# Transformer layer with differential and dilated attention and a squared-ReLU MLP

A Trainium2 kernel in raw Bass, and a series of changes to it. Each change is traced through the code, then its result is given.

The kernel computes one layer for 256 tokens: projections, attention over 16 heads, output projection, norm, a squared-ReLU MLP and a second norm. Each fp32 weight tile is loaded by the sync queue into a raw buffer, rounded by ScalarE into a `_hi` tile, and its remainder is formed by VectorE in a `_lo` tile. TensorE then adds three products per tile (hi·hi, hi·lo, lo·hi). The MLP's second matmul walks 64 weight pairs in four passes; pair q normally lives in one of two halves of `w_hi`/`w_lo`, sums go to `low_ps` or `high_ps`, and the final pairs run as a tail ordered by output bank. Counting semaphores such as `plain_rounded`, `plain_split`, `plain_used` and `hid_summed` order the engines.

## The inputs

The reference program's inputs, by name, type and shape:

~~~text
x: float32 [1, 256, 2048]
w_in: float32 [1, 2048, 6144]
lambda_q1: float32 [1, 64]
lambda_k1: float32 [1, 64]
lambda_q2: float32 [1, 64]
lambda_k2: float32 [1, 64]
subln_g: float32 [1, 128]
w_out: float32 [1, 2048, 2048]
ln1_g: float32 [1, 2048]
ln1_b: float32 [1, 2048]
w_ff1: float32 [1, 2048, 8192]
w_ff2: float32 [1, 8192, 2048]
ln2_g: float32 [1, 2048]
ln2_b: float32 [1, 2048]
~~~

## The kernel

This version passes the check below. Parts that the changes do not touch are left out, as marked.

~~~python
import concourse.bass as bass
import numpy as np
from concourse import mybir
P = 128
F32 = mybir.dt.float32
F32R = mybir.dt.float32r
ALU = mybir.AluOpType
ACT = mybir.ActivationFunctionType
AX = mybir.AxisListType
SEQ, D_MODEL, D_FF, HEAD_DIM = 256, 2048, 8192, 128
TT = SEQ // P
HEADS = D_MODEL // HEAD_DIM
N_DIFF = HEADS // 2
HALF_DIM = HEAD_DIM // 2
KT = D_MODEL // P
KT_FF = D_FF // P
NC = 512
CHUNKS = D_MODEL // NC
CHUNKS_FF = D_FF // NC
KU = 2
SLOTS = 4
UPH = KT // KU
GROUPS = 4
PER_GROUP = HEADS // GROUPS
IN_CHUNKS = 3 * GROUPS
U_OUT = UPH * IN_CHUNKS
U_FF1 = U_OUT + UPH * CHUNKS
TPC = NC // P
WARM_UP = 10
SPARE = 2
BY_TOK = SLOTS + SPARE
PIECES = [(tt, c) for tt in range(TT) for c in range(CHUNKS)]
OUT_ORDER = ([(n, k) for n in range(2) for k in range(UPH - 2)]
             + [(n, k) for k in (UPH - 2, UPH - 1) for n in range(2)]
             + [(n, k) for n in range(2, CHUNKS) for k in range(UPH)])
OUT_END = [OUT_ORDER.index((n, UPH - 1)) + 1 for n in range(CHUNKS)]
SCORE_AT = [24 * (h // 4) + 22 + (6 if h < HEADS - 4 else 3) * (h % 4) for h in range(HEADS)]
STEP = [3 if h < HEADS - 4 else 2 for h in range(HEADS)]
PROBS_AT = [SCORE_AT[h] + STEP[h] for h in range(HEADS)]
VALUES_AT = [SCORE_AT[h] + 2 * STEP[h] for h in range(HEADS)]
OUTPUT_AT = [SCORE_AT[h] + 3 * STEP[h] for h in range(N_DIFF)]
KQ = 4
X_AT = [4 * UPH + 2 * k for k in range(UPH)]
IN_PLAN = []
for group in range(GROUPS):
    pairs = [(which, group, half) for half in range(2) for which in range(2)]
    IN_PLAN += [(2, group, 0)] + pairs if group == 0 else pairs + [(2, group, 0)]
IN_UNITS = [(c, k) for c, (which, group, half) in enumerate(IN_PLAN)
            for k in range(UPH if which == 2 else KT // KQ)]
CHUNK_END = [max(u for u, (c, k) in enumerate(IN_UNITS) if c == i) for i in range(len(IN_PLAN))]
ROPE_CHUNK = [i for i, (which, group, half) in enumerate(IN_PLAN) if which < 2]
VALUE_CHUNK = [i for i, (which, group, half) in enumerate(IN_PLAN) if which == 2]
ROPE_AFTER = [CHUNK_END[i] for i in ROPE_CHUNK]
VALUES_AFTER = [CHUNK_END[i] for i in VALUE_CHUNK]
FF_PARTS = ((0, 7), (7, 16))
HID_AT = [2 * 2 * TPC * (c - (0 if c < FF_PARTS[0][1] else FF_PARTS[0][1])) for c in range(CHUNKS_FF)]
HALF = D_MODEL // 2
FF1_PART = UPH * FF_PARTS[0][1]
PASSES = [(part, half) for part in range(2) for half in range(2)]
PAIRS = [(p, t) for p, (part, half) in enumerate(PASSES)
         for t in range(TPC * FF_PARTS[part][0], TPC * FF_PARTS[part][1], 2)]
PASS_START = [min(q for q, (of, t) in enumerate(PAIRS) if of == p) for p in range(len(PASSES))]
PASS_END = [max(q for q, (of, t) in enumerate(PAIRS) if of == p) + 1 for p in range(len(PASSES))]
PART_END = PASS_END[1]
PAIR_SLOT = [q % 3 if q < PART_END else (1, 0, 2)[(q - PART_END) % 3] for q in range(len(PAIRS))]
PAIR_LAP = [PAIR_SLOT[:q].count(PAIR_SLOT[q]) + 1 for q in range(len(PAIRS))]
TAIL = 3
LAST_PIECES = [(0, slice(0, 1024)), (0, slice(1024, 2048)), (1, slice(0, 512)),
               (1, slice(512, 1024)), (1, slice(1024, 1536)), (1, slice(1536, 1792)),
               (1, slice(1792, 2048))]
LAMBDA_INIT = 0.8 - 0.6
EPS = 1e-5
ALPHA = 2.0 ** 0.25
NEG = -1e30
ROPE_THETA = 10000.0
DILATION_CONFIGS = ((128, 1), (512, 4), (2048, 16))
KEYS = P + SEQ
T_ID = 0
T_ROPE_A = T_ID + P
T_ROPE_B = T_ROPE_A + 2 * SEQ
T_MASK_A = T_ROPE_B + 2 * SEQ
T_MASK_B = T_MASK_A + KEYS
T_COLS = T_MASK_B + KEYS
def constant_table():
    table = np.zeros((P, T_COLS), np.float32)
    table[:, T_ID:T_ID + P] = np.eye(P, dtype=np.float32)
    for at, dim in ((T_ROPE_A, HALF_DIM), (T_ROPE_B, HEAD_DIM)):
        exponent = np.arange(0, dim, 2, dtype=np.float32) / np.float32(dim)
        inverse = np.float32(1.0) / np.power(np.float32(ROPE_THETA), exponent)
        angle = (np.arange(SEQ, dtype=np.float32)[:, None] * inverse[None, :]).astype(np.float32)
        cos, sin = np.cos(angle), np.sin(angle)
        for n, whole in enumerate((np.concatenate([cos, cos], 1), np.concatenate([-sin, sin], 1))):
            table[:, at + n * SEQ:at + (n + 1) * SEQ] = np.tile(whole.T, (P // dim, 1))
# ... lines 94 to 98 left out
    for at, added in ((T_MASK_A, np.where(causal, 0.0, NEG)),
                      (T_MASK_B, np.where(count > 0, np.log(np.maximum(count, 1)), NEG))):
        table[:, at:at + P] = added[:P, :P]
        table[:, at + P:at + KEYS] = added[P:, :]
    return table
def keys_of(tt):
    return slice(0, P) if tt == 0 else slice(P, KEYS)
def hybrid_layer(nc, x, x_turned, w_in, lq1, lk1, lq2, lk2, subln_g, w_out, ln1_g, ln1_b, w_ff1, w_ff2,
                 ln2_g, ln2_b, table, out):
    base = -(-nc.sbuf_base // 64) * 64
    KB = 1024
    def at(name, shape, dtype, offset):
        return nc.alloc_sbuf_tensor_at(name, shape, dtype, offset=base + offset)
    w_raw = at("w_raw", [P, SLOTS, KU * NC], F32, 0)
    w_hi = at("w_hi", [P, SLOTS, KU * NC], F32R, 16 * KB)
# ... lines 114 to 119 left out
    x1T = at("x1T", [P, KT, 2, SEQ], F32R, X0)
    x1T_hi, x1T_lo = x1T[:, :, 0, :], x1T[:, :, 1, :]
    H0 = X0 + 32 * KB
    hid = at("hid", [P, 96 * KB // 4], F32R, H0)
    zeros = at("zeros", [P, P], F32, H0)
    ln2_gb = at("ln2_gb", [P, 2, D_MODEL], F32, H0)
    mixT_hi = at("mixT_hi", [P, HEADS, SEQ], F32R, H0)
    mixT_lo = at("mixT_lo", [P, HEADS, SEQ], F32R, H0 + 16 * KB)
    xT = at("xT", [P, KT, 2, SEQ], F32R, H0 + 32 * KB)
    xT_hi, xT_lo = xT[:, :, 0, :], xT[:, :, 1, :]
    ln1_gb = at("ln1_gb", [P, 2, D_MODEL], F32, H0 + 64 * KB)
    side_hi = at("side_hi", [P, SLOTS, KU * NC], F32R, H0 + 32 * KB)
    side_lo = at("side_lo", [P, SLOTS, KU * NC], F32R, H0 + 48 * KB)
    side_raw = at("side_raw", [P, SLOTS, KU * NC], F32, H0 + 80 * KB)
    A0 = H0 + 80 * KB
    tables = at("tables", [P, T_COLS - P], F32, A0)
    qk_sum = at("qk_sum", [P, 2, SEQ], F32, A0 + 8 * KB)
    qk_rot = at("qk_rot", [P, 2, SEQ], F32, A0 + 10 * KB)
    qk_cos = at("qk_cos", [P, 2, SEQ], F32, A0 + 12 * KB)
    scores = at("scores", [P, 2, KEYS], F32, A0 + 19 * KB)
    qT = at("qT", [P, 2, PER_GROUP, SEQ], F32, X0)
    kT = at("kT", [P, 2, PER_GROUP, SEQ], F32, X0 + 8 * KB)
    v_sb = at("v_sb", [P, TT, NC], F32, X0 + 16 * KB)
    probs = at("probs", [P, 2, KEYS], F32, X0 + 20 * KB)
    x_raw = at("x_raw", [P, KT, SEQ], F32, A0 + 24 * KB)
    y1 = at("y1", [P, TT, D_MODEL], F32, A0 + 24 * KB)
    E0 = H0 + 120 * KB
    last_lo = at("last_lo", [P, 4 * NC], F32R, E0)
    last_hi = at("last_hi", [P, 4 * NC], F32R, H0 + 96 * KB)
    more_raw = [at("more_raw0", [P, 4 * NC], F32, H0 + 86 * KB),
                at("more_raw1", [P, 4 * NC], F32, X0 + 12 * KB)]
    final_probs = at("final_probs", [P, KEYS], F32, 48 * KB)
    probsT = at("probsT", [P, KEYS], F32, 48 * KB + 1536)
    o_sb = at("o_sb", [P, TT, P], F32, 48 * KB + 3072)
    squares = at("squares", [P, TT, P], F32, A0 + 22 * KB)
    def part(first, n):
        return small[:, first:first + n]
    neg_max, row_sum = part(0, 4), part(4, 4)
    inv_sums = [part(8, 4), part(100, 4)]
    diff_scale, sum_sq, o_scale = part(12, 2), part(14, 2), part(16, 2)
    mean_sq, root = part(18, 2), part(20, 2)
    minus_half, subln = part(22, 2), part(24, 1)
    subln_scaled, neg_lam, lam_sum, lam_exp = part(25, 1), part(26, 1), part(28, 2), part(30, 2)
    mean_var, inv_std, var_eps = part(32, 4), part(36, 2), part(38, 2)
    eps_sum = part(42, 2)
    stats = part(48, TT * CHUNKS * 6)
    lam_in = at("lam_in", [P, 4, HALF_DIM], F32, A0 + 23 * KB)
    lam_prod = at("lam_prod", [P, 2, HALF_DIM], F32, H0 + 64 * KB)
    spare_out_hi = at("spare_out_hi", [P, SPARE, KU * NC], F32R, X0 + 16 * KB)
    spare_lo = at("spare_lo", [P, SPARE, KU * NC], F32R, X0 + 24 * KB)
    def bank(name, first, count):
        return nc.alloc_psum_tensor(name, [P, count, NC], F32)
    low_ps, high_ps = bank("low_ps", 0, 2 * TT), bank("high_ps", 4, 2 * TT)
    proj_ps = [low_ps[:, 0:TT, :], low_ps[:, TT:2 * TT, :]]
    acc_ps = proj_ps[0]
    scores_ps = high_ps[:, 0:2, :]
    turn_ps, out_ps = high_ps[:, 2:3, :], high_ps[:, 3:4, :]
    piece_ps = [scores_ps[:, 0, :], scores_ps[:, 1, :], turn_ps[:, 0, :], out_ps[:, 0, :]]
    sems = {}
    def sem(name):
        sems[name] = nc.alloc_semaphore(name)
        return sems[name]
    w_loaded = [sem(f"w_loaded{s}") for s in range(SLOTS)]
    side_loaded = [sem(f"side_loaded{s}") for s in range(SLOTS)]
# ... lines 184 to 212 left out
    pair_loaded = [sem(f"pair_loaded{s}") for s in range(3)]
    plain_rounded, plain_split, plain_used = sem("plain_rounded"), sem("plain_split"), sem("plain_used")
    y2_summed, tail_done, tail_summed = sem("y2_summed"), sem("tail_done"), sem("tail_summed")
    y2_stats, y2_ready, stored = sem("y2_stats"), sem("y2_ready"), sem("stored")
    x_d = x.rearrange("b (t p) d -> p (b t) d", p=P)
    out_d = out.rearrange("b (t p) d -> p (b t) d", p=P)
    def by_unit(w):
        return w.rearrange("l (u k p) (c n) -> p (l u) k c n", k=KU, p=P, n=NC)
    w_qk_d = w_in.rearrange("l (u k p) (c n) -> p (l u) k c n", k=KQ, p=P, n=2 * P)
    w_in_d, w_out_d, w_ff1_d = by_unit(w_in), by_unit(w_out), by_unit(w_ff1)
    w_ff2_d = w_ff2.rearrange("l (t p) (h n) -> p (l t) h n", p=P, n=HALF)
    def ff1_raw(n):
        u = U_FF1 + n
        return (n % SLOTS, u // SLOTS) if n < FF1_PART else ((n + 2) % SLOTS, u // SLOTS)
    def banks_of(i):
        return low_ps if i % 2 else high_ps
    def hid_block(c, b, low):
        first = (HID_AT[c] + (2 * TPC if low else 0) + b) * P
        return hid[:, first:first + P]
    def hid_part(c, low):
        first = (HID_AT[c] + (2 * TPC if low else 0)) * P
        return hid[:, first:first + 2 * TPC * P]
    def pair_raw(q):
        s = PAIR_SLOT[q]
        if s == 2:
            return more_raw[PASSES[PAIRS[q][0]][0]][:, :]
        return w_raw[:, 2 * s:2 * s + 2, :].rearrange("p s n -> p (s n)")
    def plain_home(q):
        if q == len(PAIRS) - 1:
            return last_hi[:, :], last_lo[:, :]
        where = slice(2 * (q % 2), 2 * (q % 2) + 2)
        return (w_hi[:, where, :].rearrange("p s n -> p (s n)"),
                w_lo[:, where, :].rearrange("p s n -> p (s n)"))
    def sums_of(p):
        return high_ps if p in (1, 2) else low_ps
    def maps_of(h):
        return 2 if h < N_DIFF else 1
    def in_chunk(i):
        g, part = i // 3, i % 3
        return 6 * (g // 2) + 2 * part + g % 2
    def load_chunk_unit(sp, w, u, row, chunk, slot, back=SLOTS):
        if u >= SLOTS:
            sp.wait_ge(w_split, u - (back - 1))
        dst = w_raw[:, slot, :].rearrange("p (k n) -> p k n", k=KU)
        sp.dma_start(dst, w[:, row, :, chunk, :]).then_inc(w_loaded[slot], 16)
    def load_in_unit(sp, u):
        c, k = IN_UNITS[u]
        which, group, half = IN_PLAN[c]
        chunk = in_chunk(3 * group + which)
        if which == 2:
            load_chunk_unit(sp, w_in_d, u, k, chunk, u % SLOTS)
            return
        sp.wait_ge(w_split, u - (SLOTS - 1))
        sp.dma_start(w_raw[:, u % SLOTS, :].rearrange("p (k n) -> p k n", k=KQ),
                     w_qk_d[:, k, :, 2 * chunk + half, :]).then_inc(w_loaded[u % SLOTS], 16)
    def sync_program(sp):
        for k in range(UPH):
            pair = slice(KU * k, KU * (k + 1))
            sp.dma_start(x_raw[:, pair, :], x_turned[:, pair, :]).then_inc(x_loaded[k], 16)
            if k < SLOTS:
                for kk, loaded in enumerate((half_loaded[k], w_loaded[k])):
# ... lines 274 to 293 left out
        for i in range(1, FF_PARTS[0][1]):
            for k in range(UPH):
                load_chunk_unit(sp, w_ff1_d, UPH * i + (U_FF1 + k), k, i, k % SLOTS)
        for q in range(PART_END):
            load_pair(sp, q)
        for i in range(*FF_PARTS[1]):
            for k in range(UPH):
                load_late_unit(sp, i, k)
        for q in range(PART_END, len(PAIRS)):
            load_pair(sp, q)
            if q == PASS_START[3] + 12:
                sp.wait_ge(plain_used, PASS_END[2] + 2)
                for n, v in enumerate((ln2_g, ln2_b)):
                    sp.dma_start(ln2_gb[:, n, :], v.partition_broadcast(P).rearrange(
                        "p l d -> p (l d)")).then_inc(gb2_loaded, 16)
        for i, (tt, cols) in enumerate(LAST_PIECES):
            sp.wait_ge(y2_ready, i + 1)
            sp.dma_start(out_d[:, tt, cols], y1[:, tt, cols]).then_inc(stored, 16)
        sp.wait_ge(stored, 16 * len(LAST_PIECES))
    def load_late_unit(sp, i, k):
        n = UPH * i + k
        if n < FF1_PART + SLOTS:
            sp.wait_ge(plain_split, PART_END - (1 if n < FF1_PART + 2 else 0))
        else:
            sp.wait_ge(w_split, U_FF1 + n - (SLOTS - 1))
# ... lines 319 to 321 left out
    def load_pair(sp, q):
        p, t = PAIRS[q]
        part, half = PASSES[p]
        first = q - (PART_END if part else 0)
        if first < 2:
            sp.wait_ge(w_split, U_FF1 + UPH * FF_PARTS[part][1] - 2 + 2 * first)
        elif first == 2:
            sp.wait_ge(w_used, U_FF1 + (UPH * CHUNKS_FF if part else UPH))
        else:
# ... lines 331 to 334 left out
    def tensor_program(pe):
        def warm_up(count):
            for _ in range(count):
                pe.matmul(proj_ps[1][:, 0, 0:P], zeros[:, :], zeros[:, :], start=True, stop=True)
# ... lines 339 to 348 left out
        def half_products(k, home, left_hi, left_lo, acc, cols, kts, tt):
            right_hi, right_lo, slot = home
            toks = slice(tt * P, (tt + 1) * P)
            for kk in range(KU):
# ... lines 353 to 359 left out
                ins = pe.matmul(acc[:, tt, 0:cols], lo[:, toks], right_hi[:, slot, w],
                                start=False, stop=(t == kts - 1))
            return ins
        def products(u, k, left_hi, left_lo, acc, cols, kts, free=None, tok_done=None, tts=(0, 1),
                     home=None):
# ... lines 365 to 368 left out
            for tt in tts:
# ... lines 370 to 374 left out
                if tt == TT - 1:
                    ins.then_inc(w_used, 1)
                elif tok_done is not None and KU * (k + 1) == kts:
                    ins.then_inc(tok_done, 1)
        def tok_by_tok(unit, first, count, inside=None):
            for tt in range(TT):
                for k in range(first, first + count):
                    unit(k, tts=(tt,))
                    if inside and (tt, k) in inside:
                        inside[tt, k]()
# ... lines 385 to 419 left out
        def turn_output(h):
            pe.wait_ge(o_ready, h + 1)
            for tt in range(TT):
                ins = pe.transpose(out_ps[:, 0, SEQ + tt * P:SEQ + (tt + 1) * P], o_sb[:, tt, :],
                                   ident_t[:, :])
            ins.then_inc(o_turned, 1)
# ... lines 426 to 434 left out
        def qk_products(u, k, banks):
            pe.wait_ge(w_split, u + 1)
            slot = u % SLOTS
            for b in range(2):
                for kk in range(KQ):
                    t = KQ * k + kk
                    cols = slice(kk * 2 * P + b * P, kk * 2 * P + (b + 1) * P)
                    def of_hi():
                        return pe.matmul(banks[:, b, :], w_hi[:, slot, cols],
                                         xT[:, t, :, :].rearrange("p h t -> p (h t)"),
                                         start=(t == 0), stop=(t == KT - 1))
                    def of_lo():
                        return pe.matmul(banks[:, b, 0:SEQ], w_lo[:, slot, cols], xT[:, t, 0, :],
                                         start=False, stop=False)
                    if t == 0:
# ... lines 450 to 472 left out
        def in_unit(u):
# ... lines 474 to 479 left out
            if c == 0:
                if k < SLOTS:
                    first_unit(k)
                    return
                pe.wait_ge(x_split, k + 1)
            if IN_PLAN[c][0] == 2:
# ... lines 486 to 494 left out
        def out_unit(i, tts=(0, 1)):
            n, k = OUT_ORDER[i]
            def free(tt):
                if n == 0:
                    pe.wait_ge(qk_summed, 4 * GROUPS)
                elif n == 1:
                    pe.wait_ge(v_copied, GROUPS)
                else:
# ... lines 503 to 516 left out
            def free(tt):
                pe.wait_ge(y1_summed, TT * (CHUNKS - 2) + tt + 1)
# ... lines 519 to 530 left out
        def hidden_unit(i, k, banks):
            if k == 0 and i > 1:
                if i == 2:
                    pe.wait_ge(hid_split, 1)
                elif i < FF_PARTS[1][0] + 2 and i >= FF_PARTS[1][0]:
                    pe.wait_ge(y2_summed, TT * (i - FF_PARTS[1][0] + 1))
                else:
# ... lines 538 to 540 left out
            for b in (2, 3, 0, 1) if i == 1 else range(TPC):
                if k == 0 and i == 1 and b == 0:
                    pe.wait_ge(relu_done, TT)
                for kk in range(KU):
                    t = KU * k + kk
                    cols = slice(kk * NC + b * P, kk * NC + (b + 1) * P)
                    def of_hi():
                        return pe.matmul(banks[:, b, :], w_hi[:, slot, cols],
                                         x1T[:, t, :, :].rearrange("p h t -> p (h t)"),
                                         start=(t == 0), stop=(t == KT - 1))
                    def of_lo():
                        return pe.matmul(banks[:, b, 0:SEQ], w_lo[:, slot, cols], x1T[:, t, 0, :],
                                         start=False, stop=False)
                    if t == 0:
# ... lines 555 to 560 left out
        def three(acc, c, block, right_hi, right_lo, start, stop):
            hi, lo = hid_block(c, block, False), hid_block(c, block, True)
            pe.matmul(acc, hi, right_hi, start=start, stop=False)
            pe.matmul(acc, hi, right_lo, start=False, stop=False)
            return pe.matmul(acc, lo, right_hi, start=False, stop=stop)
        def sums_free(p):
            if p in (0, 2):
                pe.wait_ge(hid_summed, FF_PARTS[p // 2][1] - 2)
            elif p == 1:
                pe.wait_ge(hid_summed, FF_PARTS[0][1] - 1)
            else:
                pe.wait_ge(hid_summed, CHUNKS_FF - 1)
        def plain_products(q, n, tt, half, opens, last):
            p, t = PAIRS[q]
            c, b = t // TPC, 2 * (t % TPC)
            hi, lo = plain_home(q)
            cols = slice(n * HALF + half * NC, n * HALF + (half + 1) * NC)
            return three(sums_of(p)[:, 2 * tt + half, :], c, b + 2 * n + tt, hi[:, cols], lo[:, cols],
                         opens, last)
        def pair_group(q):
            p, t = PAIRS[q]
            if PASSES[p][1] == 0:
                pe.wait_ge(hid_split, t // TPC + 1)
            if q == PASS_START[p]:
                sums_free(p)
            pe.wait_ge(plain_split, q + 1)
            for n in range(2):
                for tt in range(TT):
                    for half in range(2):
                        ins = plain_products(q, n, tt, half, q == PASS_START[p] and n == 0,
                                             q == PASS_END[p] - 1 and n == 1)
            ins.then_inc(plain_used, 1)
        after = {(0, 0): 2, (0, 2): 3, (0, 5): 4, (1, 0): 5, (1, 1): 6, (1, 3): 7}
        tok_by_tok(first_ff1_unit, 0, UPH,
                   {when: lambda i=i: transpose_piece(i) for when, i in after.items()})
        for i in range(1, FF_PARTS[0][1]):
            for k in range(UPH):
                hidden_unit(i, k, banks_of(i))
                if (i, k) == (1, 1):
                    turn_hidden()
        for q in range(PART_END):
            pair_group(q)
        for i in range(*FF_PARTS[1]):
            for k in range(UPH):
                hidden_unit(i, k, banks_of(i))
        for q in range(PART_END, len(PAIRS) - TAIL):
            pair_group(q)
        for tt in range(TT):
            for half in range(2):
                for q in range(len(PAIRS) - TAIL, len(PAIRS)):
                    pe.wait_ge(plain_split, q + 1)
                    for n in range(2):
                        ins = plain_products(q, n, tt, half, False, q == len(PAIRS) - 1 and n == 1)
                ins.then_inc(tail_done, 1)
    def scalar_program(act):
        def round_unit(u, slot, lap, back=SLOTS, units=1):
            act.wait_ge(w_loaded[slot], 16 * lap)
            if u >= SLOTS:
                act.wait_ge(w_used, u - (back - 1))
            act.activation(w_hi[:, slot, :], w_raw[:, slot, :], ACT.Copy).then_inc(w_rounded, units)
        def round_spare(n, slot, lap, hi):
            act.wait_ge(w_loaded[slot], 16 * lap)
            act.activation(hi[:, n, :], w_raw[:, slot, :], ACT.Copy).then_inc(w_rounded, 1)
        def step(n):
            round_unit(n + SLOTS, n % SLOTS, n // SLOTS + 2)
        def ahead_mlp(first, k, back=SLOTS, units=1):
            round_unit(first + (k + SLOTS), k % SLOTS, first // SLOTS + (k // SLOTS + 1),
                       back=back, units=units)
        def round_x(i):
            act.wait_ge(x_loaded[i], 16)
            act.activation(xT_hi[:, i * KU:(i + 1) * KU, :], x_raw[:, i * KU:(i + 1) * KU, :],
                           ACT.Copy).then_inc(x_rounded, 1)
        def copy_v(g):
            i = VALUE_CHUNK[g]
            act.wait_ge(w_used, CHUNK_END[i] + 1)
            act.activation(v_sb[:, :, :], proj_ps[i % 2][:, :, :], ACT.Copy).then_inc(v_copied, 1)
# ... lines 637 to 658 left out
        def copy_probsT(h):
            act.wait_ge(probs_turned, h + 1)
            act.activation(probsT[:, :], turn_ps[:, 0, 0:KEYS], ACT.Copy).then_inc(probsT_copied, 1)
# ... lines 662 to 669 left out
        def scale_output(h):
            act.wait_ge(scale_ready, h + 1)
            for tt in range(TT):
                ins = act.activation(o_sb[:, tt, :], out_ps[:, 0, tt * P:(tt + 1) * P], ACT.Copy,
                                     scale=o_scale[:, tt:tt + 1])
            ins.then_inc(o_ready, 1)
# ... lines 676 to 682 left out
        def attention_before(n):
            if n - 1 in SCORE_AT:
                exponentials(SCORE_AT.index(n - 1))
# ... lines 686 to 724 left out
        def round_piece(i):
            tt, c = PIECES[i]
            act.wait_ge(turned, i + 1)
            act.activation(x1T_hi[:, c * TPC:(c + 1) * TPC, tt * P:(tt + 1) * P],
                           piece_ps[i % 4].rearrange("p (k t) -> p k t", k=TPC),
                           ACT.Copy).then_inc(turn_rounded, 1)
        last_out = U_OUT + UPH * (CHUNKS - 1)
        def round_side(k):
            act.wait_ge(side_loaded[k], 16)
            act.activation(side_hi[:, k, :], side_raw[:, k, :], ACT.Copy).then_inc(side_rounded, 1)
# ... lines 735 to 741 left out
        for k in range(SLOTS):
            round_piece(k)
            ahead_mlp(U_FF1, k, back=2 * SLOTS, units=SLOTS + 1 if k == 0 else 1)
        for i in range(SLOTS, len(PIECES)):
            round_piece(i)
        def relu_first(tt):
            if tt == 0:
                act.wait_ge(ff1_done, 1)
            else:
                act.wait_ge(w_used, U_FF1 + UPH)
            act.activation(relu[:, tt, :], acc_ps[:, tt, :], ACT.Relu).then_inc(relu_done, 1)
        def round_first_hidden():
            act.wait_ge(hid_turned, 1)
            act.activation(hid_part(0, False), scores_ps.rearrange("p b n -> p (b n)"),
                           ACT.Copy).then_inc(hid_rounded, 1)
        def copy_low_part(i):
            act.wait_ge(w_used, UPH * i + (U_FF1 + UPH))
            act.wait_ge(hid_split, i)
            act.activation(hidden[:, :, :].rearrange("p (k h) t -> p k (h t)", h=TT),
                           banks_of(i)[:, :, SEQ:2 * SEQ], ACT.Copy).then_inc(hid_copied, 1)
        def round_hidden(i):
            act.wait_ge(hid_squared, i + 1)
            act.activation(hid_part(i, False), hidden[:, :, :].rearrange("p b t -> p (b t)"),
                           ACT.Copy).then_inc(hid_rounded, 1)
        def round_late(n):
            slot, lap = ff1_raw(n)
            act.wait_ge(w_loaded[slot], 16 * lap)
            if n < FF1_PART + SLOTS:
                act.wait_ge(plain_used, PART_END - (1 if n < FF1_PART + 2 else 0))
            else:
                act.wait_ge(w_used, U_FF1 + n - (SLOTS - 1))
            act.activation(w_hi[:, n % SLOTS, :], w_raw[:, slot, :], ACT.Copy).then_inc(w_rounded, 1)
        def round_pair(q):
            part = PASSES[PAIRS[q][0]][0]
            first = q - (PART_END if part else 0)
            act.wait_ge(pair_loaded[PAIR_SLOT[q]], 32 * PAIR_LAP[q])
            if q == len(PAIRS) - 1:
                act.wait_ge(plain_used, PASS_END[0])
            elif first < 2:
                act.wait_ge(w_used, U_FF1 + UPH * FF_PARTS[part][1] - 2 + 2 * first)
            else:
                act.wait_ge(plain_used, q - 1)
            act.activation(plain_home(q)[0], pair_raw(q), ACT.Copy).then_inc(plain_rounded, 1)
        relu_first(0)
        for k in range(SLOTS, UPH - 1):
            ahead_mlp(U_FF1, k)
        relu_first(1)
        ahead_mlp(U_FF1, UPH - 1)
        for i in range(1, FF_PARTS[0][1]):
            for k in range(UPH if i < FF_PARTS[0][1] - 1 else UPH - SLOTS):
                if i == 1 and k == 2:
                    round_first_hidden()
                if i > 1 and k == 1:
                    round_hidden(i - 1)
                ahead_mlp(UPH * i + U_FF1, k)
            if i < FF_PARTS[0][1] - 1:
                copy_low_part(i)
        round_pair(0)
        round_pair(1)
        copy_low_part(FF_PARTS[0][1] - 1)
        round_hidden(FF_PARTS[0][1] - 1)
        for q in range(2, PART_END):
            round_pair(q)
        for n in range(FF1_PART, FF1_PART + SLOTS):
            round_late(n)
        for i in range(*FF_PARTS[1]):
            for k in range(UPH if i < FF_PARTS[1][1] - 1 else UPH - SLOTS):
                if i > FF_PARTS[1][0] and k == 1:
                    round_hidden(i - 1)
                round_late(UPH * i + k + SLOTS)
            if i < FF_PARTS[1][1] - 1:
                copy_low_part(i)
        round_pair(PART_END)
        round_pair(PART_END + 1)
        copy_low_part(FF_PARTS[1][1] - 1)
        round_hidden(FF_PARTS[1][1] - 1)
        for q in range(PART_END + 2, len(PAIRS)):
            round_pair(q)
    def vector_program(dve):
        def split_unit(u, slot, units=1):
            dve.wait_ge(w_rounded, u + 1)
            dve.tensor_tensor(w_lo[:, slot, :], w_raw[:, slot, :], w_hi[:, slot, :].bitcast(F32),
                              ALU.subtract).then_inc(w_split, units)
        def split_spare(n, u, slot, hi):
            dve.wait_ge(w_rounded, u + 1)
            dve.tensor_tensor(spare_lo[:, n, :], w_raw[:, slot, :], hi[:, n, :].bitcast(F32),
                              ALU.subtract).then_inc(w_split, 1)
        def ahead(first, k, units=1):
            split_unit(first + (k + SLOTS), k % SLOTS, units)
        def split_x(i):
            dve.wait_ge(x_rounded, i + 1)
            hi, lo = (t[:, i * KU:(i + 1) * KU, :] for t in (xT_hi, xT_lo))
            dve.tensor_tensor(lo, x_raw[:, i * KU:(i + 1) * KU, :], hi.bitcast(F32),
                              ALU.subtract).then_inc(x_split, 1)
        def rope_table(r, n):
            t0 = (T_ROPE_A if r // 4 < GROUPS // 2 else T_ROPE_B) - P + n * SEQ
            return tables[:, t0:t0 + SEQ].unsqueeze(1).to_broadcast([P, 2, SEQ])
        def sum_qk(r):
            dve.wait_ge(low_copied, r + 1)
            dve.tensor_tensor(qk_sum[:, :, :], proj_ps[ROPE_CHUNK[r] % 2][:, :, 0:SEQ],
                              qk_sum[:, :, :], ALU.add).then_inc(qk_summed, 1)
            dve.wait_ge(qk_summed, r + 1)
            dve.tensor_tensor(qk_cos[:, :, :], qk_sum[:, :, :], rope_table(r, 0),
                              ALU.mult).then_inc(rope_terms, 1)
# ... lines 846 to 875 left out
        def combine(h):
            inv_sum = inv_sums[h % 2]
            dve.wait_ge(sum_inverted, h + 1)
            if maps_of(h) == 1:
# ... lines 880 to 882 left out
                ins.then_inc(combined, 1)
                return
            dve.scalar_tensor_tensor(out=diff_scale, in0=row_sum[:, 0:4:2], scalar=neg_lam,
                                     in1=inv_sum[:, 1:4:2], op0=ALU.mult,
# ... lines 887 to 902 left out
        def attention_before(n):
            if n in SCORE_AT:
                mask_and_max(SCORE_AT.index(n))
            if n - 1 in SCORE_AT:
                invert_sums(SCORE_AT.index(n - 1))
                combine(SCORE_AT.index(n - 1))
# ... lines 909 to 939 left out
        def lam_combine():
            dve.wait_ge(lam_exped, 1)
            dve.scalar_tensor_tensor(out=neg_lam, in0=lam_exp[:, 1:2], scalar=LAMBDA_INIT,
                                     in1=lam_exp[:, 0:1], op0=ALU.subtract,
                                     op1=ALU.subtract).then_inc(lam_ready, 1)
            dve.wait_ge(lam_ready, 1)
# ... lines 946 to 969 left out
        def tok_stats(n, tt, y, summed, stat_done):
            dve.wait_ge(summed, TT * n + tt + 1)
            cols = slice(n * NC, (n + 1) * NC)
            first = tt * CHUNKS * 6 + n * 6
            dve.bn_stats(stats[:, first:first + 6], y[:, tt, cols]).then_inc(stat_done, 1)
        def tok_moments(tt, stat_done):
            dve.wait_ge(stat_done, TT * (CHUNKS - 1) + tt + 1)
            dve.bn_aggr(mean_var[:, 2 * tt:2 * tt + 2],
                        stats[:, tt * CHUNKS * 6:(tt + 1) * CHUNKS * 6]).then_inc(moments, 1)
        def centre(norm, tt, cols, y, gb):
            dve.wait_ge(moments, TT * norm + tt + 1)
            dve.scalar_tensor_tensor(out=y[:, tt, cols], in0=y[:, tt, cols],
                                     scalar=mean_var[:, 2 * tt:2 * tt + 1], in1=gb[:, 0, cols],
                                     op0=ALU.subtract, op1=ALU.mult).then_inc(centred, 1)
        def finish_norm(norm, count, tt, cols, y, gb, ready):
            dve.wait_ge(centred, count)
            dve.wait_ge(std_ready, TT * norm + tt + 1)
            dve.scalar_tensor_tensor(out=y[:, tt, cols], in0=y[:, tt, cols],
                                     scalar=inv_std[:, tt:tt + 1], in1=gb[:, 1, cols],
                                     op0=ALU.mult, op1=ALU.add).then_inc(ready, 1)
# ... lines 990 to 997 left out
        def sums_done(tt):
            add_residual(CHUNKS - 1, y1, proj_ps[(CHUNKS - 1) % 2], out_done, U_FF1, y1_summed, (tt,))
            tok_stats(CHUNKS - 1, tt, y1, y1_summed, y1_stats)
            tok_moments(tt, y1_stats)
        def norm_piece(i):
            tt, c = PIECES[i]
            cols = slice(c * NC, (c + 1) * NC)
            centre(0, tt, cols, y1, ln1_gb)
            finish_norm(0, i + 1, tt, cols, y1, ln1_gb, x1_ready)
        def split_piece(i):
            tt, c = PIECES[i]
            dve.wait_ge(turn_rounded, i + 1)
            where = (slice(None), slice(c * TPC, (c + 1) * TPC), slice(tt * P, (tt + 1) * P))
            dve.tensor_tensor(x1T_lo[where], piece_ps[i % 4].rearrange("p (k t) -> p k t", k=TPC),
                              x1T_hi[where].bitcast(F32), ALU.subtract).then_inc(turn_split, 1)
        last_out = U_OUT + UPH * (CHUNKS - 1)
        def split_side(k):
            dve.wait_ge(side_rounded, k + 1)
            dve.tensor_tensor(side_lo[:, k, :], side_raw[:, k, :], side_hi[:, k, :].bitcast(F32),
                              ALU.subtract).then_inc(side_split, 1)
# ... lines 1018 to 1047 left out
        def square_first():
            dve.wait_ge(relu_done, TT)
            dve.tensor_tensor(relu[:, :, :], relu[:, :, :], relu[:, :, :], ALU.mult).then_inc(
                hid_squared, 1)
        def split_first_hidden():
            dve.wait_ge(hid_rounded, 1)
            dve.tensor_tensor(hid_part(0, True), scores_ps.rearrange("p b n -> p (b n)"),
                              hid_part(0, False).bitcast(F32), ALU.subtract).then_inc(hid_split, 1)
        def square_hidden(i):
            whole = hidden[:, :, :].rearrange("p (k h) t -> p k (h t)", h=TT)
            dve.wait_ge(hid_copied, i)
            dve.tensor_tensor(whole, banks_of(i)[:, :, 0:SEQ], whole, ALU.add).then_inc(hid_summed, 1)
            dve.wait_ge(hid_summed, i)
            dve.scalar_tensor_tensor(out=whole, in0=whole, scalar=0.0, in1=whole, op0=ALU.max,
                                     op1=ALU.mult).then_inc(hid_squared, 1)
        def split_hidden(i):
            dve.wait_ge(hid_rounded, i + 1)
            dve.tensor_tensor(hid_part(i, True), hidden[:, :, :].rearrange("p b t -> p (b t)"),
                              hid_part(i, False).bitcast(F32), ALU.subtract).then_inc(hid_split, 1)
        def split_late(n):
            dve.wait_ge(w_rounded, U_FF1 + n + 1)
            slot = n % SLOTS
            dve.tensor_tensor(w_lo[:, slot, :], w_raw[:, ff1_raw(n)[0], :], w_hi[:, slot, :].bitcast(F32),
                              ALU.subtract).then_inc(w_split, 1)
        def split_pair(q):
            hi, lo = plain_home(q)
            dve.wait_ge(plain_rounded, q + 1)
            dve.tensor_tensor(lo, pair_raw(q), hi.bitcast(F32), ALU.subtract).then_inc(plain_split, 1)
        def add_pass(p):
            part, half = PASSES[p]
            dve.wait_ge(plain_used, PASS_END[p])
            cols = slice(half * HALF, (half + 1) * HALF)
            for tt in range(TT):
                mine = y1[:, tt, cols].rearrange("p (b n) -> p b n", b=2)
                dve.scalar_tensor_tensor(out=mine, in0=mine, scalar=1.0 if part else ALPHA,
                                         in1=sums_of(p)[:, 2 * tt:2 * tt + 2, :], op0=ALU.mult,
                                         op1=ALU.add).then_inc(y2_summed, 1)
        def add_tail(tt, first, count, done, summed):
            dve.wait_ge(tail_done, done)
            cols = slice(HALF + first * NC, HALF + (first + count) * NC)
            dve.tensor_tensor(y1[:, tt, cols].rearrange("p (b n) -> p b n", b=count),
                              y1[:, tt, cols].rearrange("p (b n) -> p b n", b=count),
                              sums_of(3)[:, 2 * tt + first:2 * tt + first + count, :],
                              ALU.add).then_inc(tail_summed, 1)
            dve.wait_ge(tail_summed, summed)
        def final_stats(tt, n):
            first = tt * CHUNKS * 6 + n * 6
            dve.bn_stats(stats[:, first:first + 6], y1[:, tt, n * NC:(n + 1) * NC]).then_inc(y2_stats, 1)
        def final_moments(tt, counted):
            dve.wait_ge(y2_stats, counted)
            dve.bn_aggr(mean_var[:, 2 * tt:2 * tt + 2],
                        stats[:, tt * CHUNKS * 6:(tt + 1) * CHUNKS * 6]).then_inc(moments, 1)
        for k in range(SLOTS, UPH):
            ahead(U_FF1, k)
        square_first()
        for i in range(1, FF_PARTS[0][1]):
            for k in range(UPH if i < FF_PARTS[0][1] - 1 else UPH - SLOTS):
                if i == 1 and k == 2:
                    split_first_hidden()
                if i > 1 and k == 1:
                    split_hidden(i - 1)
                ahead(UPH * i + U_FF1, k)
            if i < FF_PARTS[0][1] - 1:
                square_hidden(i)
        split_pair(0)
        split_pair(1)
        square_hidden(FF_PARTS[0][1] - 1)
        split_pair(2)
        split_hidden(FF_PARTS[0][1] - 1)
        for q in range(3, PART_END):
            split_pair(q)
            if q == PASS_START[1]:
                add_pass(0)
        for n in range(FF1_PART, FF1_PART + 2):
            split_late(n)
        add_pass(1)
        for n in range(FF1_PART + 2, FF1_PART + SLOTS):
            split_late(n)
        for i in range(*FF_PARTS[1]):
            for k in range(UPH if i < FF_PARTS[1][1] - 1 else UPH - SLOTS):
                if i > FF_PARTS[1][0] and k == 1:
                    split_hidden(i - 1)
                split_late(UPH * i + k + SLOTS)
            if i < FF_PARTS[1][1] - 1:
                square_hidden(i)
        split_pair(PART_END)
        split_pair(PART_END + 1)
        square_hidden(FF_PARTS[1][1] - 1)
        split_pair(PART_END + 2)
        split_pair(PART_END + 3)
        split_hidden(FF_PARTS[1][1] - 1)
        for q in range(PART_END + 4, len(PAIRS)):
            split_pair(q)
            if q == PASS_START[3]:
                add_pass(2)
            if q == PASS_START[3] + 2:
                dve.wait_ge(y2_summed, 3 * TT)
                for n in range(2):
                    for tt in range(TT):
                        final_stats(tt, n)
        dve.wait_ge(gb2_loaded, 32)
        count = len(PIECES)
        for tt in range(TT):
            pieces = [cols for t, cols in LAST_PIECES if t == tt]
            if tt == 0:
                add_tail(0, 0, 2, 2, 1)
                final_stats(0, 2)
                final_stats(0, 3)
            else:
                add_tail(1, 1, 1, 4, 3)
                final_stats(1, 3)
            final_moments(tt, 6 + TT * tt)
            centre(1, tt, pieces[0], y1, ln2_gb)
            for cols, following in zip(pieces, pieces[1:] + [None]):
                if following is not None:
                    centre(1, tt, following, y1, ln2_gb)
                elif tt == 0:
                    add_tail(1, 0, 1, 3, 2)
                    final_stats(1, 2)
                count += 1
                finish_norm(1, count, tt, cols, y1, ln2_gb, y2_ready)
    def gpsimd_program(pool):
        pool.wait_ge(powers_ready, 2)
        def rms_scale(h):
            pool.wait_ge(squared, h + 1)
            pool.tensor_tensor(mean_sq, sum_sq, eps_sum, ALU.add).then_inc(mean_ready, 1)
# ... lines 1174 to 1203 left out
        def _(sp):
            sync_program(sp)
        @block.tensor
        def _(pe):
            tensor_program(pe)
        @block.scalar
        def _(act):
            scalar_program(act)
        @block.vector
        def _(dve):
            vector_program(dve)
        @block.gpsimd
        def _(pool):
            gpsimd_program(pool)
_INS = ["x", "x_turned", "w_in", "lambda_q1", "lambda_k1", "lambda_q2", "lambda_k2", "subln_g", "w_out",
        "ln1_g", "ln1_b", "w_ff1", "w_ff2", "ln2_g", "ln2_b"]
def kernel(**inputs):
# ... lines 1221 to 1229 left out
    args = [nc.dram_tensor(n, a.shape, mybir.dt.from_np(a.dtype), kind="ExternalInput").ap()
            for n, a in arrays.items()]
    out = nc.dram_tensor("out_0", inputs["x"].shape, F32, kind="ExternalOutput").ap()
    hybrid_layer(nc, *args, out)
    result = run_bass_kernel_spmd(nc, [arrays], core_ids=[0])
    return result.results[0]["out_0"]
~~~

## The check

Each version is built for the chip and then run in the instruction-level simulator with its race detector on. The run must end, and the outputs must be finite and agree with the reference within bounds. A version can fail by a data race (a PSUM bank conflict among them), a semaphore race, a deadlock, NaN or inf, wrong values, a read of memory that it has not written, or a refusal by the build. The simulator fills memory that was never written with NaN and refuses most reads of bytes that still belong to an earlier tile.

## Change 1, to the kernel above

~~~diff
--- before.py
+++ after.py
@@ -143,9 +143,6 @@
     probs = at("probs", [P, 2, KEYS], F32, X0 + 20 * KB)
     x_raw = at("x_raw", [P, KT, SEQ], F32, A0 + 24 * KB)
     y1 = at("y1", [P, TT, D_MODEL], F32, A0 + 24 * KB)
-    E0 = H0 + 120 * KB
-    last_lo = at("last_lo", [P, 4 * NC], F32R, E0)
-    last_hi = at("last_hi", [P, 4 * NC], F32R, H0 + 96 * KB)
     more_raw = [at("more_raw0", [P, 4 * NC], F32, H0 + 86 * KB),
                 at("more_raw1", [P, 4 * NC], F32, X0 + 12 * KB)]
     final_probs = at("final_probs", [P, KEYS], F32, 48 * KB)
@@ -238,13 +235,11 @@
             return more_raw[PASSES[PAIRS[q][0]][0]][:, :]
         return w_raw[:, 2 * s:2 * s + 2, :].rearrange("p s n -> p (s n)")
     def plain_home(q):
-        if q == len(PAIRS) - 1:
-            return last_hi[:, :], last_lo[:, :]
         where = slice(2 * (q % 2), 2 * (q % 2) + 2)
         return (w_hi[:, where, :].rearrange("p s n -> p (s n)"),
                 w_lo[:, where, :].rearrange("p s n -> p (s n)"))
     def sums_of(p):
-        return high_ps if p in (1, 2) else low_ps
+        return high_ps if p % 2 else low_ps
     def maps_of(h):
         return 2 if h < N_DIFF else 1
     def in_chunk(i):
@@ -775,9 +770,7 @@
             part = PASSES[PAIRS[q][0]][0]
             first = q - (PART_END if part else 0)
             act.wait_ge(pair_loaded[PAIR_SLOT[q]], 32 * PAIR_LAP[q])
-            if q == len(PAIRS) - 1:
-                act.wait_ge(plain_used, PASS_END[0])
-            elif first < 2:
+            if first < 2:
                 act.wait_ge(w_used, U_FF1 + UPH * FF_PARTS[part][1] - 2 + 2 * first)
             else:
                 act.wait_ge(plain_used, q - 1)
~~~

The change drops `last_hi` and `last_lo`, so the last pair uses the `w_hi`/`w_lo` halves and the ordinary `plain_used` wait, and makes `sums_of` choose banks by pass parity, with `TAIL` still 3. Two things are to be checked: whether `plain_used` can reach the count the last `round_pair` awaits, and whether `sums_free(2)` waits until the hidden chunk last held in `low_ps` has been summed.

`pair_group` raises `plain_used` once per call, and the second loop that calls it runs over `range(PART_END, len(PAIRS) - TAIL)`. With 64 pairs and `TAIL` at 3, the calls cover pairs 0 to 60; the tail raises only `tail_done`. The count ends at 61, while `round_pair(63)` now waits for `q - 1`, which is 62. That wait can never be met, but it stands at the last pair.

Pass 2 opens at pair 28, and `sums_of(2)` is now `low_ps`. `banks_of(15)` is `low_ps` too, since 15 is odd. `sums_free(2)` waits for `hid_summed` 14, which `square_hidden(14)` supplies without chunk 15. Pair 28 further needs `hid_split` 8 and `plain_split` 29, and `split_pair(PART_END)` precedes `square_hidden(15)`. `copy_low_part(15)` waits for `w_used` and `hid_split` 15, and neither counts pair 28. TensorE writes the banks ScalarE reads, unordered: a collision under the Trainium skill's "PSUM — Partial Sum Buffer". It is met 35 pairs before the stuck wait.

Verdict: it fails with a data race.

Result: the version failed with a data race.

~~~text
PsumBankConflict: PSUM bank conflict (core 0): Activation READ(low_ps) and the earlier PE WRITE(low_ps) both use PSUM bank 0, partitions 0-31, and nothing orders them: the earlier instruction is PE instruction #4703 and engine Activation is only synchronized with PE instructions through #4690. Two engines may not access one 2048-byte PSUM bank within the same 32-partition quadrant at the same time, reads included and whether or not their bytes overlap (here partitions 0-127 on PE and 0-127 on Activation): the bank is one single-ported RAM per partition and the hardware does not arbitrate. On trn2 the NEFF runs to completion and NRT reports TRAINIUM_NC_ERROR_TYPE_PSUM_COLLISION (NRT_EXEC_COMPLETED_WITH_ERR, code 1004), a colliding read can return corrupted data and a colliding Activation or DVE write is mostly dropped; measured for every pairing of a PE write, an Activation read or write and a DVE read or write in one block, clean across quadrants and across banks. Order the two with a semaphore wait, or put them on different banks. (neuron-cc's scheduler fences such pairs, in a pass concourse does not run; Tile serializes the accesses to each PSUM bank.)
[cut]
~~~

## Change 2, to the kernel above

~~~diff
--- before.py
+++ after.py
@@ -64,7 +64,7 @@
 PART_END = PASS_END[1]
 PAIR_SLOT = [q % 3 if q < PART_END else (1, 0, 2)[(q - PART_END) % 3] for q in range(len(PAIRS))]
 PAIR_LAP = [PAIR_SLOT[:q].count(PAIR_SLOT[q]) + 1 for q in range(len(PAIRS))]
-TAIL = 3
+TAIL = 2
 LAST_PIECES = [(0, slice(0, 1024)), (0, slice(1024, 2048)), (1, slice(0, 512)),
                (1, slice(512, 1024)), (1, slice(1024, 1536)), (1, slice(1536, 1792)),
                (1, slice(1792, 2048))]
@@ -238,8 +238,6 @@
             return more_raw[PASSES[PAIRS[q][0]][0]][:, :]
         return w_raw[:, 2 * s:2 * s + 2, :].rearrange("p s n -> p (s n)")
     def plain_home(q):
-        if q == len(PAIRS) - 1:
-            return last_hi[:, :], last_lo[:, :]
         where = slice(2 * (q % 2), 2 * (q % 2) + 2)
         return (w_hi[:, where, :].rearrange("p s n -> p (s n)"),
                 w_lo[:, where, :].rearrange("p s n -> p (s n)"))
@@ -775,9 +773,7 @@
             part = PASSES[PAIRS[q][0]][0]
             first = q - (PART_END if part else 0)
             act.wait_ge(pair_loaded[PAIR_SLOT[q]], 32 * PAIR_LAP[q])
-            if q == len(PAIRS) - 1:
-                act.wait_ge(plain_used, PASS_END[0])
-            elif first < 2:
+            if first < 2:
                 act.wait_ge(w_used, U_FF1 + UPH * FF_PARTS[part][1] - 2 + 2 * first)
             else:
                 act.wait_ge(plain_used, q - 1)
~~~

The change lowers `TAIL` to 2 and gives the last pair the ordinary `w_hi`/`w_lo` halves with the ordinary `plain_used` wait. Two things are to be checked: whether the remaining `pair_group` calls raise `plain_used` to the count the last `round_pair` awaits, and whether the two tail pairs keep separate `w_hi`/`w_lo` halves intact throughout the tail's four bank groups.

`pair_group` raises `plain_used` once, on its last matmul. `range(PART_END, len(PAIRS) - TAIL)` now ends with pair 61, so 62 calls are made in all. `round_pair(63)` waits for `q - 1`, which is 62, and so needs pairs 0 to 61 only. Pair 61 needs `plain_split` 62, which `split_pair(61)` gives before pair 63 is touched. The count arrives.

Pair 62 takes slots 0 and 1, pair 63 slots 2 and 3. `round_pair(62)` waits for 61, so pair 60 has left slots 0 and 1; the wait for 62 likewise frees slots 2 and 3 from pair 61. The Trainium skill's "TensorE: Matmul & The Clock Gate" has matmuls complete in program order, so the last one's increment covers its whole group. `split_pair` waits for its own pair's `plain_rounded`, so `w_lo` follows the same order. No pair is rounded or split after 63, and all four `(tt, half)` groups find both halves unchanged behind `plain_split` 63 and 64.

Verdict: it passes the check.

Result: the version passed the check.

## Change 3, to the kernel above

~~~diff
--- before.py
+++ after.py
@@ -238,8 +238,6 @@
             return more_raw[PASSES[PAIRS[q][0]][0]][:, :]
         return w_raw[:, 2 * s:2 * s + 2, :].rearrange("p s n -> p (s n)")
     def plain_home(q):
-        if q == len(PAIRS) - 1:
-            return last_hi[:, :], last_lo[:, :]
         where = slice(2 * (q % 2), 2 * (q % 2) + 2)
         return (w_hi[:, where, :].rearrange("p s n -> p (s n)"),
                 w_lo[:, where, :].rearrange("p s n -> p (s n)"))
~~~

The change gives the last pair the ordinary `w_hi`/`w_lo` halves in `plain_home`, keeping `TAIL` at 3 and the last `round_pair` wait at `PASS_END[0]`. Two things are to be checked: whether the last `round_pair` is held until earlier products have finished with that `w_hi` half, and whether all three tail pairs stay intact in `w_hi` and `w_lo` through the tail's four bank groups.

`plain_home` now gives pair 63 slots 2 and 3, the slots of pair 61, since both are odd. With `TAIL` at 3, `pair_group` covers pairs 0 to 60, and pairs 61, 62 and 63 are read in the tail, which raises no `plain_used`. `round_pair(63)` still waits for `PASS_END[0]`, which is 14. `round_pair(62)`, ahead of it on ScalarE, waits for 61, which covers pairs 0 to 60. Neither counts a tail matmul. The first group starts on pair 61 once `plain_split` is 62, and ScalarE may write pair 63 into `w_hi` under those reads. That is a data race.

Two halves also cannot hold three pairs. The first group waits for `plain_split` 64 before its pair 63 products, so by then slots 2 and 3 hold pair 63. The three later groups read pair 61 again and would multiply its hidden blocks by pair 63's weights. That second fault gives wrong sums, but the race is met earlier, inside the first group.

Verdict: it fails with a data race.

Result: the version failed with a data race.

~~~text
RaceCondition: Single-core race (core 0)
WRITE(w_hi_50) without proper synchronization with prior op READ(w_hi_50) which is PE instruction #5485, but this WRITE is only synchronized with PE instructions through #5482.
Prior Instruction I-6914 :  PE Matmult out=[dt.float32@low_ps_set:[[2048, 128], [1, 512]]] in=[dt.float32r@w_hi_50_set+2048:[[4096, 128], [1, 512]], dt.float32r@hid_57_set+15872:[[24576, 128], [1, 128]]] start_tensor_calc=False stop_tensor_calc=False tile_size=(128, 128) tile_position=(0, 0) 
Current Instruction I-8374 : ACT Activation wait:S[plain_used]>=14 out=[dt.float32r@w_hi_50_set+2048:[[4096, 128], [1, 2048]]] in=[dt.float32@more_raw1_81_set:[[2048, 128], [1, 2048]], 0, 1, 0] func=ActivationFunctionType.Copy  update:S[plain_rounded]++1
~~~
